# A change to a kernel

A Trainium2 kernel in Tile for eight cores. Each change is traced through the code before it is run; then its result is given, and at the end why.

## The inputs

From the reference program:

~~~python
D_MODEL = 1024
BATCH = 1
SEQ = 256
DEPTH = 2
GRID_W = 64
CTX_LEN = 256
MIX_W = D_MODEL // 2
N_BRANCH = 4
CHUNK = 128
GMLP_GROUPS = 4
GMLP_GD = MIX_W // GMLP_GROUPS
CONV_W = 31
MLSTM_HEADS = 4
MLSTM_DH = MIX_W // MLSTM_HEADS
QK_CONV = 3
POOL_WINDOWS = (2, 4, 8, 16)
POOL_GD = MIX_W // len(POOL_WINDOWS)
D_FF = 128 * ((8 * D_MODEL // 3 + 127) // 128)
ALPHA = (2 * DEPTH) ** 0.25
BETA = (8 * DEPTH) ** -0.25
LN_EPS = 1e-6
FFN_RES = 0.5
OFF_A = 0
OFF_B = OFF_A + 2 * MIX_W
OFF_C = OFF_B + 2 * MIX_W
OFF_C_GATES = OFF_C + 3 * MIX_W
OFF_C_O = OFF_C_GATES + 4 * MLSTM_HEADS
OFF_D = OFF_C_O + MIX_W
OFF_G = OFF_D + MIX_W
IN_COLS = OFF_G + N_BRANCH * D_MODEL
kernel_name = "hybrid_gated_branch_dit_trunk"
~~~

The reference program's inputs, by name, type and shape, before any split over the cores:

~~~text
x: bfloat16 [1, 256, 1024]
c: bfloat16 [1, 1024]
ctx: bfloat16 [1, 256, 1024]
c_ctx: bfloat16 [1024]
w_ada: bfloat16 [2, 1024, 9216]
b_ada: bfloat16 [2, 9216]
ln_g: bfloat16 [2, 3, 1024]
ln_b: bfloat16 [2, 3, 1024]
ffn_w_in: bfloat16 [2, 2, 1024, 5632]
ffn_w_out: bfloat16 [2, 2, 2816, 1024]
w_in: bfloat16 [2, 1024, 8720]
b_in: bfloat16 [2, 8720]
gmlp_ln_g: bfloat16 [2, 512]
gmlp_ln_b: bfloat16 [2, 512]
gmlp_ws: bfloat16 [2, 4, 128, 128]
gmlp_bs: bfloat16 [2, 4, 128]
conv_w: bfloat16 [2, 31, 512]
conv_b: bfloat16 [2, 512]
conv_ln_g: bfloat16 [2, 512]
conv_ln_b: bfloat16 [2, 512]
qk_conv_w: bfloat16 [2, 3, 1024]
mlstm_ln_g: bfloat16 [2, 512]
pool_w: bfloat16 [2, 4, 128, 128]
pool_scale: bfloat16 [2, 512]
w_branch: bfloat16 [2, 4, 512, 1024]
w_out: bfloat16 [2, 1024, 1024]
~~~

## The kernel

This version passes the check below. Parts that the changes do not touch are left out, as marked.

~~~python
import math
import ml_dtypes
import numpy as np
import concourse.bass as bass
import concourse.tile as tile
from concourse import mybir
D = 1024
NT = 256
KT = 8
FF = 352
MW = 512
WINDOWS = (2, 4, 8, 16)
ALPHA = 4.0 ** 0.25
EPS = 1e-6
OFF_A, OFF_B, OFF_C, OFF_GATES, OFF_CO, OFF_D, OFF_G = 0, 1024, 2048, 3584, 3600, 4112, 4624
BF, F32, I32 = mybir.dt.bfloat16, mybir.dt.float32, mybir.dt.int32
ACT = mybir.ActivationFunctionType
OP = mybir.AluOpType
GROUPS = [list(range(8))]
AXES = ("core_a", "core_b", "hbm")
BIG = 1e30
LP1, LP2, LP3 = 0.98745726, -0.40842432, 0.11465077
DEPTH = 4
FIRST = 15
def input_shard_spec():
    return {
        "x": (None, AXES, None),
        "ctx": (None, AXES, None),
        "ffn_w_out": (None, None, AXES, None),
        "w_branch": (None, None, None, AXES),
        "w_out": (None, AXES, None),
    }
def _pos_tables():
    quarter = D // 4
    t = np.arange(NT)
    r = (t // 64).astype(np.float32)
    col = (t % 64).astype(np.float32)
    freqs = np.exp(np.float32(-math.log(10000.0)) * np.arange(quarter, dtype=np.float32) / np.float32(quarter))
    er, ec = r[:, None] * freqs, col[:, None] * freqs
    pe = np.concatenate([np.sin(er), np.cos(er), np.sin(ec), np.cos(ec)], axis=-1).astype(np.float32)
    return np.ascontiguousarray(pe.reshape(8, 32, KT, 128).transpose(0, 3, 2, 1)).reshape(8, 128, 256)
def _core_tables():
    band = np.zeros((8, 192, 128), np.float32)
    inv = np.zeros((8, 128, 128), np.float32)
    mask = np.zeros((8, 128, 512), np.float32)
    flags = np.zeros((8, 128, 2), np.float32)
    s, t = np.arange(128)[:, None], np.arange(128)[None, :]
    for c in range(8):
# ... lines 49 to 51 left out
        for j in range(128):
            tt = hf * 128 + j
            a, b = max(tt - lo, 0), min(tt + hi + 1, NT)
            for q in range(a, b):
                o = q - hf * 128
                row = o if 0 <= o < 128 else (128 + o + 32 if o < 0 else 160 + o - 128)
                band[c, row, j] += 1.0
            band[c, j, j] -= b - a
            inv[c, :, j] = 1.0 / (b - a)
        for blk in range(2):
# ... lines 62 to 64 left out
        flags[c, :, 0], flags[c, :, 1] = hf, 1 - hf
    fmisc = np.concatenate([inv, flags], axis=2)
    return band, fmisc, mask
def kernel(tc: tile.TileContext, ins: dict, outs: list) -> None:
    nc = tc.nc
    V, S, T = nc.vector, nc.scalar, nc.tensor
    pid = nc.partition_id()
    grp = pid // 2
    hf = pid % 2
    band_np, fmisc_np, mask_np = _core_tables()
    bf = ml_dtypes.bfloat16
    pe_d = nc.inline_tensor(_pos_tables(), name="c_pe")
    band_d = nc.inline_tensor(band_np.astype(bf), name="c_band")
    fm_d = nc.inline_tensor(fmisc_np, name="c_fm")
    mask_d = nc.inline_tensor(mask_np.astype(bf), name="c_mask")
    identf_d = nc.inline_tensor(np.eye(128, dtype=np.float32), name="c_idf")
    sel = np.zeros((128, 258), np.float32)
    sel[0, 0:128] = 1.0
# ... lines 83 to 85 left out
    sel_d = nc.inline_tensor(sel, name="c_sel")
    from contextlib import ExitStack
    with ExitStack() as es:
        es.enter_context(tc.manual_schedule())
        cp = es.enter_context(tc.sbuf_pool(name="const", bufs=1))
        wp = es.enter_context(tc.sbuf_pool(name="wts", bufs=2))
        ap = es.enter_context(tc.sbuf_pool(name="act", bufs=1))
        pp = es.enter_context(tc.psum_pool(name="ps", bufs=1))
        cur = ["m"]
        def ps(shape, dt=F32):
            return pp.tile(shape, dt, name="ps", tag="ps" + cur[0], bufs={"c": 3, "x": 4, "m": 1}[cur[0]])
        def dma(out, in_):
            return nc.sync.dma_start(out=out, in_=in_)
        def adma(out, in_):
            return nc.scalar.dma_start(out=out, in_=in_)
        chain = []
        SYNC = mybir.DependencyInfo(mybir.DependencyClass.Sync, mybir.DependencyReason.DATA)
        def wdma(out, in_):
            i = nc.sync.dma_start(out=out, in_=in_)
            if len(chain) >= FIRST:
                tc.add_manual_dep(i.ins, chain[-DEPTH], SYNC, reason="load window")
            chain.append(i.ins.name)
            return i
        done = {}
        lab = {"c": "-", "x": "-", "m": "-"}
        now = {"c": 0.0, "x": 0.0, "m": 0.0}
        def fire(name):
            done[name] = now[cur[0]]
        def drive(procs):
            gens = dict(procs)
            waits = {}
            pe_free = 0.0
            while gens:
                ready = [st for st in gens if waits.get(st) is None or waits[st] in done]
                st = min(ready, key=lambda u: max(now[u], done.get(waits.get(u), 0.0)))
                if waits.get(st) is not None:
                    now[st] = max(now[st], done[waits[st]])
                    waits[st] = None
                cur[0] = st
                with nc.named_scope(lab[st]):
                    y = next(gens[st], None)
                if y is None:
                    del gens[st]
                    continue
                if isinstance(y, str):
                    waits[st] = y
                elif isinstance(y, tuple):
                    lat, pe = y
                    start = max(now[st], pe_free)
                    pe_free = start + pe
                    now[st] = start + lat
                else:
                    now[st] += y
        crow = cp.tile([16, 128], BF, name="crow")
        adma(crow[0:8, :], ins["c"][0, :].rearrange("(k p) -> k p", p=128))
        adma(crow[8:16, :], ins["c_ctx"][:].rearrange("(k p) -> k p", p=128))
        identf = cp.tile([128, 128], F32, name="identf")
        adma(identf[:], identf_d[:, :])
        ident = cp.tile([128, 128], BF, name="ident")
        V.tensor_copy(ident[:], identf[:])
        ada_w, ada_b = {}, {}
        def load_ada(l, s):
            w = wp.tile([128, KT, 384], BF, name="ada", tag="ada", bufs=2)
            for q in range(4):
                wdma(w[:, 2 * q:2 * q + 2, :], ins["w_ada"][l, 256 * q:256 * q + 256, bass.ds(pid * 384 + s * 3072, 384)].rearrange("(k p) c -> p k c", p=128))
            b = wp.tile([1, 384], BF, name="adab", tag="adab", bufs=2)
            adma(b[:], ins["b_ada"][l:l + 1, bass.ds(pid * 384 + s * 3072, 384)])
            ada_w[l, s], ada_b[l, s] = w, b
        load_ada(0, 0)
        xin = {}
        for st, nm in (("c", "ctx"), ("x", "x")):
            xt = ap.tile([32, 1024], BF, name="xin", tag="hs" + st)
            adma(xt[:], ins[nm][0, :, :])
            xin[st] = xt
        pe = ap.tile([128, 256], F32, name="pe", tag="xnx")
        adma(pe[:], pe_d[bass.ds(pid, 1), :, :].rearrange("o p f -> p (o f)"))
        ffw = {}
        def load_ffn(l, f):
            wi = wp.tile([128, KT, 2, FF], BF, name="ffi", tag="ffi")
            for h in range(2):
                for q in range(4):
                    wdma(wi[:, 2 * q:2 * q + 2, h, :],
                         ins["ffn_w_in"][l, f, 256 * q:256 * q + 256, bass.ds(pid * FF + h * 2816, FF)].rearrange("(k p) c -> p k c", p=128))
            wo = wp.tile([128, 3, 1024], BF, name="ffo", tag="ffo")
            for q in range(2):
                wdma(wo[:, q, :], ins["ffn_w_out"][l, f, 128 * q:128 * q + 128, :])
            wdma(wo[0:96, 2, :], ins["ffn_w_out"][l, f, 256:352, :])
            ffw[l, f] = (wi, wo)
        load_ffn(0, 0)
        ones_b = cp.tile([128, 128], BF, name="ones_b")
        V.memset(ones_b[:], 1.0)
        ones_f = cp.tile([128, 128], F32, name="ones_f")
        V.memset(ones_f[:], 1.0)
        mean_b = cp.tile([128, 128], BF, name="mean_b")
        V.memset(mean_b[:], 1.0 / 1024)
        zrow = cp.tile([33, 256], F32, name="zrow")
        V.memset(zrow[:], 0.0)
        sel_t = cp.tile([128, 258], F32, name="sel_t")
        adma(sel_t[:], sel_d[:, :])
        lnrow = cp.tile([96, 128], BF, name="lnrow")
        adma(lnrow[0:48, :], ins["ln_g"][:, :, :].rearrange("l s (t p) -> (l s t) p", p=128))
        adma(lnrow[48:96, :], ins["ln_b"][:, :, :].rearrange("l s (t p) -> (l s t) p", p=128))
        lnt = cp.tile([128, 2, 2, 3, 8], F32, name="lnt")
        lna = cp.tile([128, 2, 2, 3, 8], F32, name="lna")
        pt = ps([128, 96], BF)
        T.transpose(pt[:], lnrow[:], ident[0:96, 0:96])
        V.tensor_copy(lnt[:].rearrange("p a b c d -> p (a b c d)"), pt[:])
        V.tensor_scalar(lna[:].rearrange("p a b c d -> p (a b c d)"), pt[:], ALPHA, None, OP.mult)
        band = cp.tile([128, 2, 128], BF, name="band")
        fmisc = cp.tile([128, 130], F32, name="fmisc")
        maskt = cp.tile([128, 512], BF, name="maskt")
        inv_t = fmisc[:, 0:128]
        flag_l, flag_r = fmisc[:, 128:129], fmisc[:, 129:130]
        pt = ps([128, 16], BF)
        T.transpose(pt[:], crow[:], ident[0:16, 0:16])
        th = ap.tile([128, 16], F32, name="cth", tag="cth", bufs=1)
        S.activation(th[:], pt[:], ACT.Tanh, scale=0.5)
        cx = ap.tile([128, 16], F32, name="cx", tag="cx", bufs=1)
        V.scalar_tensor_tensor(cx[:], th[:], 1.0, pt[:], OP.add, OP.mult)
        scond = cp.tile([128, KT, 2], BF, name="scond")
        V.tensor_scalar(scond[:].rearrange("p k s -> p s k"), cx[:].rearrange("p (s k) -> p s k", s=2), 0.5, None, OP.mult)
        SI = {"x": 0, "c": 1}
        coll_n = [0]
        def collect(out_ap, in_ap, stream, **pat):
            with tc.collective(replica_groups=GROUPS, shared_outs=[out_ap], sems=1, stream=stream) as cc:
                inc = cc.remote_dma_broadcast_einops(out_ap, in_ap, remote_sem=cc.sems[0], **pat)
                cc.wait_inc(cc.sems[0], inc, acquire=[out_ap])
        mods = {}
        gvec = {}
        def make_mods(batch, nm):
            n = len(batch)
            send = cp.tile([128, n * 6], F32, name="msend" + nm)
            for bi, (l, s) in enumerate(batch):
                w, b = ada_w[l, s], ada_b[l, s]
                p = ps([128, 3, 2])
                for i in range(3):
                    for k in range(KT):
                        T.matmul(p[:, i, :], w[:, k, i * 128:(i + 1) * 128], scond[:, k, :], start=k == 0, stop=False)
                    T.matmul(p[:, i, :], b[0:1, i * 128:(i + 1) * 128], ones_b[0:1, 0:2], start=False, stop=True)
                V.tensor_copy(send[:, bi * 6:bi * 6 + 6], p[:].rearrange("p a b -> p (a b)"))
            recv = cp.tile([128, 8, n * 6], F32, name="mrecv" + nm)
            collect(recv[:], send[:], "m", repeat="R p f -> S p R f")
            for bi, (l, s) in enumerate(batch):
                m = cp.tile([128, 2, 24], F32, name=f"mods{l}{s}")
                V.tensor_copy(m[:].rearrange("p s (r i) -> p r i s", r=8), recv[:, :, bi * 6:bi * 6 + 6].rearrange("p r (i s) -> p r i s", s=2))
                mods[l, s] = m
                gv = cp.tile([128, 2, 8], F32, name=f"gv{l}{s}")
                V.tensor_scalar(gv[:], m[:, :, 16:24], 0.5, None, OP.mult)
                gvec[l, s] = gv
                V.tensor_scalar(m[:, :, 8:16], m[:, :, 8:16], 1.0, None, OP.add)
        make_mods([(0, 0)], "a")
        G1, B1 = {}, {}
        def make_aff(l, s, l2, s2):
            m = mods[l2, s2]
            g1 = cp.tile([128, 2, 8], F32, name=f"G1{l}{s}")
            b1 = cp.tile([128, 2, 8], F32, name=f"B1{l}{s}")
            lg = lnt[:, 0, l, s, :].unsqueeze(1).broadcast_to([128, 2, 8])
            lb = lnt[:, 1, l, s, :].unsqueeze(1).broadcast_to([128, 2, 8])
            V.tensor_tensor(g1[:], m[:, :, 8:16], lg, OP.mult)
            V.tensor_tensor(b1[:], m[:, :, 8:16], lb, OP.mult)
            V.tensor_tensor(b1[:], b1[:], m[:, :, 0:8], OP.add)
            G1[l, s], B1[l, s] = g1, b1
        hT = {}
        for st in "cx":
            h = cp.tile([128, KT, 320], BF, name=f"hT{st}")
# ... lines 251 to 253 left out
        def gather_h(st, hm):
            h = hT[st]
            collect(h[:, :, 32:288], hm[:], st, repeat="R p k f -> S p k (R f)")
            return h
        ha = {}
        hcur = {}
        for st in "cx":
            pt = ps([128, 8, 32], BF)
            for k in range(KT):
                T.transpose(pt[:, k, :], xin[st][:, k * 128:(k + 1) * 128], ident[0:32, 0:32])
            z = ap.tile([128, 8, 32], F32, name="z0", tag="z" + st)
            if st == "x":
                V.tensor_tensor(z[:].rearrange("p a b -> p (a b)"), pt[:].rearrange("p a b -> p (a b)"), pe[:], OP.add)
            else:
                V.tensor_copy(z[:], pt[:])
            hm = ap.tile([128, 8, 32], BF, name="hm", tag="hm" + st)
            m = mods[0, 0]
            for k in range(KT):
                V.tensor_scalar(hm[:, k, :], z[:, k, :], m[:, SI[st], 8 + k:9 + k], m[:, SI[st], k:k + 1], OP.mult, OP.add)
            h_al = ap.tile([128, 8, 32], F32, name="ha", tag="ha" + st)
            S.activation(h_al[:], z[:], ACT.Copy, scale=ALPHA)
            ha[st] = h_al
            hcur[st] = gather_h(st, hm)
        mxw = {}
        UC = {"k": OFF_C + 512, "v": OFF_C + 1024, "q": OFF_C, "o": OFF_CO, "u": OFF_A, "av": OFF_A + 512,
              "Ba": OFF_B, "Bg": OFF_B + 512, "D": OFF_D}
        UN = list(UC)
        RT, RB = {}, {}
        nrow = 0
        for nm, n in (("bin", 7), ("binod", 2), ("binG", 4), ("conv_b", 1), ("gmlp_bs", 1), ("gmlp_ln_g", 1), ("gmlp_ln_b", 1),
                      ("conv_ln_g", 1), ("conv_ln_b", 1), ("mlstm_ln_g", 1), ("pool_scale", 1), ("qw", 3), ("kw", 3), ("conv_w", 31)):
            RB[nm] = nrow
            for l in range(2):
                for i in range(n):
                    RT[nm, l, i] = nrow
                    nrow += 1
        vrow = cp.tile([nrow, 128], BF, name="vrow")
        BINROW = {"u": ("bin", 0), "av": ("bin", 1), "Ba": ("bin", 2), "Bg": ("bin", 3), "q": ("bin", 4), "k": ("bin", 5), "v": ("bin", 6),
                  "o": ("binod", 0), "D": ("binod", 1)}
        gm = cp.tile([128, 2, 2, 128], BF, name="gm")
        wg16 = cp.tile([128, 2, KT, 16], BF, name="wg16")
        bg16 = cp.tile([1, 2, 16], BF, name="bg16")
        def load_small():
            gs = bass.ds(grp * 128, 128)
            def rows(nm, n):
                return vrow[RB[nm]:RB[nm] + 2 * n, :]
            for l in range(2):
                b = ins["b_in"][l:l + 1, :]
                for nm, off, n, st_ in (("bin", 0, 7, 512), ("binod", OFF_CO, 2, 512)):
                    dst = vrow[RT[nm, l, 0]:RT[nm, l, 0] + n, :]
                    adma(dst, b[:, off:off + n * st_].rearrange("o (n c) -> (o n) c", c=st_)[:, gs])
                adma(vrow[RT["binG", l, 0]:RT["binG", l, 0] + 4, :], b[:, OFF_G:OFF_G + 4096].rearrange("o (n c) -> (o n) c", c=1024)[:, bass.ds(pid * 128, 128)])
            for nm in ("gmlp_ln_g", "gmlp_ln_b", "conv_ln_g", "conv_ln_b", "mlstm_ln_g", "pool_scale", "conv_b"):
                adma(rows(nm, 1), ins[nm][:, gs])
            adma(rows("gmlp_bs", 1), ins["gmlp_bs"][:, bass.ds(grp, 1), :].rearrange("a b c -> (a b) c"))
            for l in range(2):
                adma(vrow[RT["qw", l, 0]:RT["qw", l, 0] + 3, :], ins["qk_conv_w"][l, :, gs])
                adma(vrow[RT["kw", l, 0]:RT["kw", l, 0] + 3, :], ins["qk_conv_w"][l, :, bass.ds(grp * 128 + 512, 128)])
                adma(vrow[RT["conv_w", l, 0]:RT["conv_w", l, 0] + 31, :], ins["conv_w"][l, :, gs])
                adma(gm[:, l, 0, :], ins["gmlp_ws"][l, bass.ds(grp, 1), :, :].rearrange("a b c -> (a b) c"))
                adma(gm[:, l, 1, :], ins["pool_w"][l, bass.ds(grp, 1), :, :].rearrange("a b c -> (a b) c"))
                adma(wg16[:, l], ins["w_in"][l, :, OFF_GATES:OFF_GATES + 16].rearrange("(k p) c -> p k c", p=128))
            adma(bg16[:], ins["b_in"][:, OFF_GATES:OFF_GATES + 16].rearrange("(o l) c -> o l c", o=1))
            adma(band[:, 0, :], band_d[bass.ds(pid, 1), 0:128, :].rearrange("o p f -> p (o f)"))
            adma(band[0:64, 1, :], band_d[bass.ds(pid, 1), 128:192, :].rearrange("o p f -> p (o f)"))
            adma(fmisc[:], fm_d[bass.ds(pid, 1), :, :].rearrange("o p f -> p (o f)"))
            adma(maskt[:], mask_d[bass.ds(pid, 1), :, :].rearrange("o p f -> p (o f)"))
        vec = cp.tile([128, nrow], F32, name="vec")
        vh = cp.tile([128, nrow], F32, name="vh")
        def prep_vectors():
            pt = ps([128, nrow], BF)
            T.transpose(pt[:], vrow[:], ident[0:nrow, 0:nrow])
            V.tensor_copy(vec[:], pt[:])
            V.tensor_scalar(vh[:], pt[:], 0.5, None, OP.mult)
        def vcol(tab, nm, l, i=0):
            r = RT[nm, l, i]
            return tab[:, r:r + 1]
        def bcol(tab, u, l):
            nm, i = BINROW[u]
            return vcol(tab, nm, l, i)
        def add_row(out, nm, l, i, n):
            r = RT[nm, l, i]
            T.matmul(out, ident[0:nrow, r:r + 1].broadcast_to([nrow, n]), vrow[:], start=False, stop=True)
        def load_mixer_big(l):
            d = mxw[l] = {}
            w = wp.tile([128, KT, 9, 128], BF, name="wmix", tag="wmix", bufs=1)
            for i, u in enumerate(UN):
                for q in range(2):
                    wdma(w[:, 4 * q:4 * q + 4, i, :], ins["w_in"][l, 512 * q:512 * q + 512, bass.ds(grp * 128 + UC[u], 128)].rearrange("(k p) c -> p k c", p=128))
                d[u] = w[:, :, i, :]
            wG = wp.tile([128, KT, 4, 128], BF, name="wG", tag="wG", bufs=1)
            for i in range(4):
                for q in range(2):
                    wdma(wG[:, 4 * q:4 * q + 4, i, :], ins["w_in"][l, 512 * q:512 * q + 512, bass.ds(pid * 128 + (OFF_G + i * 1024), 128)].rearrange("(k p) c -> p k c", p=128))
            wb = wp.tile([128, 16, 128], BF, name="wb", tag="wb", bufs=1)
            for q in range(4):
                wdma(wb[:, 4 * q:4 * q + 4, :], ins["w_branch"][l, q, :, :].rearrange("(g p) c -> p g c", p=128))
            wo = wp.tile([128, 1024], BF, name="wo", tag="wo", bufs=1)
            wdma(wo[:], ins["w_out"][l, :, :])
            d.update(wG=wG, wb=wb, wo=wo)
        prepd = {}
        def prep_mixer(l):
            d = prepd[l] = {}
            dg = wp.tile([128, 37, 128], BF, name="dg", tag="dg", bufs=1)
            for i in range(37):
                col = vcol(vh, "conv_w", l, i) if i < 31 else vcol(vec, "qw", l, i - 31) if i < 34 else vcol(vec, "kw", l, i - 34)
                V.tensor_scalar(dg[:, i, :], ident[:], col, None, OP.mult)
                if i % 6 == 5:
                    yield 1.0
            pw = ps([128, 128], BF)
            T.transpose(pw[:], gm[:, l, 0, :], ident[:])
            wsT = wp.tile([128, 128], BF, name="wsT", tag="wsT")
            V.tensor_copy(wsT[:], pw[:])
            pr = ps([1, 3, 128])
            T.matmul(pr[:, 0, :], ones_b[:, 0:1], wsT[:], start=True, stop=True)
            T.matmul(pr[:, 1, :], vcol(vec, "gmlp_bs", l), identf[:], start=True, stop=True)
            T.matmul(pr[:, 2, :], vcol(vec, "gmlp_ln_b", l), identf[:], start=True, stop=True)
            prow = wp.tile([1, 3, 128], F32, name="prow", tag="prow", bufs=1)
            V.tensor_scalar(prow[:, 0:2, :], pr[:, 0:2, :], 0.5, None, OP.mult)
            V.tensor_copy(prow[:, 2, :], pr[:, 2, :])
            pT = ps([128, 128])
            T.matmul(pT[:], prow[:, 2, :], prow[:, 0, :], start=True, stop=False)
            T.matmul(pT[:], ones_f[0:1, :], prow[:, 1, :], start=False, stop=True)
            Tt = wp.tile([128, 128], F32, name="Tt", tag="Tt")
            V.tensor_copy(Tt[:], pT[:])
            wg4 = wp.tile([128, KT, 4], BF, name="wg4", tag="wg4")
            V.tensor_copy(wg4[:], wg16[:, l].rearrange("p k (t h) -> p k t h", h=4)[:, :, :, bass.ds(grp, 1)].rearrange("p k t o -> p k (t o)"))
            bg4 = wp.tile([1, 4], BF, name="bg4", tag="bg4")
            V.tensor_copy(bg4[:], bg16[:, l].rearrange("p (t h) -> p t h", h=4)[:, :, bass.ds(grp, 1)].rearrange("p t o -> p (t o)"))
            d.update(dg=dg, wsT=wsT, Tt=Tt, wg4=wg4, bg4=bg4)
        def rsqrt(v, shape, tag):
            si = ap.tile(shape, I32, name="rs_i", tag="rsi" + tag)
            V.tensor_scalar(si[:], v.bitcast(I32), 1, -1, OP.logical_shift_right, OP.bitwise_xor)
            y = ap.tile(shape, I32, name="rs_y", tag="rsy" + tag)
            V.tensor_scalar_add_int(y[:], si[:], 0x5F3759DF + 1)
            r = y[:].bitcast(F32)
            for it in range(3):
                a = ap.tile(shape, F32, name="rs_a", tag="rsa" + tag)
                V.scalar_tensor_tensor(a[:], r, -0.5, r, OP.mult, OP.mult)
                V.tensor_tensor(a[:], a[:], v, OP.mult)
                o = ap.tile(shape, F32, name="rs_o", tag=f"rso{it}" + tag)
                V.scalar_tensor_tensor(o[:], a[:], 1.5, r, OP.add, OP.mult)
                r = o[:]
            return r
        def out_and_scatter(st, lhs_list, rhs_list, gv):
            yp = ap.tile([128, 8, 8, 32], BF, name="yp", tag="yp" + st, bufs=1)
# ... lines 400 to 414 left out
            rc = ap.tile([128, 8, 256], BF, name="rc", tag="rc" + st)
# ... lines 416 to 418 left out
        def ffn(l, f, st):
# ... lines 420 to 423 left out
            hid = ap.tile([128, 3, 256], BF, name="hid", tag="hid" + st)
            for ct in range(3):
# ... lines 426 to 430 left out
                t = ap.tile([128, 256], F32, name="ft", tag="ft" + st, bufs=1)
# ... lines 432 to 439 left out
        def ln_own(l, s, st, final=False):
# ... lines 441 to 446 left out
            z = ap.tile([128, 8, 32], F32, name="z", tag="z" + st)
            V.tensor_tensor(z[:], p[:], ha[st][:], OP.add)
            zz = ap.tile([128, 8, 2, 32], BF, name="zz", tag="zz" + st)
# ... lines 450 to 455 left out
            mean = ap.tile([128, 32], F32, name="mean", tag="mean" + st)
            V.tensor_copy(mean[:], q[:, 0, :])
            var = ap.tile([128, 32], F32, name="var", tag="var" + st)
# ... lines 459 to 465 left out
            hm = ap.tile([128, 8, 32], BF, name="hm", tag="hm" + st)
# ... lines 467 to 480 left out
            h_al = ap.tile([128, 8, 32], F32, name="ha", tag="ha" + st)
# ... lines 482 to 486 left out
        for st in "cx":
            for dd, nm in ((rowA, "A"), (rowB, "B"), (rowM, "M")):
                dd[st] = cp.tile([33, 256], F32, name=f"row{nm}{st}")
                V.memset(dd[st][:], 0.0)
        Lr, Fr = {}, {}
        for st in "cx":
            for dd, nm in ((Lr, "L"), (Fr, "F")):
                dd[st] = cp.tile([128, 2, 33], F32, name=f"gr{nm}{st}")
                V.memset(dd[st][:], 0.0)
        vext, acol, kTt = {}, {}, {}
        for st in "cx":
            vext[st] = cp.tile([128, 2, 129], BF, name="vext" + st)
            V.memset(vext[st][:, :, 128:129], 1.0)
            acol[st] = cp.tile([128, 2, 2], F32, name="acol" + st)
            kTt[st] = cp.tile([128, 256], BF, name="kT" + st)
        kpre = {}
        for st in "cx":
            kpre[st] = cp.tile([128, 258], BF, name="kpre" + st)
            V.memset(kpre[st][:, 0:1], 0.0)
            V.memset(kpre[st][:, 257:258], 0.0)
        def silu_from(psrc, dst, n):
            t = ap.tile([128, n], F32, name="sl", tag="sl" + cur[0])
            S.activation(t[:], psrc, ACT.Tanh, scale=0.5)
            V.scalar_tensor_tensor(dst, t[:], 1.0, psrc, OP.add, OP.mult)
        def token_ln(src, dst, mean, rstd):
            V.tensor_scalar(dst, src, mean, rstd, OP.subtract, OP.mult)
        def gelu2(src, n, tag):
            x = ap.tile([128, n], F32, name="gx", tag="gx" + cur[0])
            V.tensor_copy(x[:], src)
            t = ap.tile([128, n], F32, name="gt", tag="gt" + cur[0])
            S.activation(t[:], src, ACT.Square)
            V.tensor_scalar(t[:], t[:], 0.044715, 1.0, OP.mult, OP.add)
            V.tensor_tensor(t[:], t[:], x[:], OP.mult)
            S.activation(t[:], t[:], ACT.Tanh, scale=math.sqrt(2.0 / math.pi))
            o = ap.tile([128, n], F32, name="go", tag="go" + tag)
            V.scalar_tensor_tensor(o[:], t[:], 1.0, x[:], OP.add, OP.mult)
            return o
        def log1p01(e, shape, tag):
            y = ap.tile(shape, F32, name="ly", tag="ly" + tag)
# ... lines 526 to 528 left out
            ex = ap.tile(shape, F32, name="lx", tag="lx" + tag)
            S.activation(ex[:], y[:], ACT.Exp)
            a = ap.tile(shape, F32, name="lna", tag="lna" + tag)
# ... lines 532 to 537 left out
        def mixer(l, st, full=True):
# ... lines 539 to 549 left out
            e = ap.tile([128, 2, 2], F32, name="ge", tag="ge" + st)
# ... lines 551 to 555 left out
            if full:
                hs = ap.tile([128, KT, 192], BF, name="hs", tag="hs" + st, bufs=1)
# ... lines 558 to 567 left out
            A, B, M = rowA[st], rowB[st], rowM[st]
            def transposes():
                for c in range(2):
                    T.transpose(rp[:, 0, c * 128:(c + 1) * 128], lr[:, c, :], identf[:])
                    T.transpose(rp[:, 1, c * 128:(c + 1) * 128], fr[:, c, :], identf[:])
            def scans():
                bi = [0.0, 0.0] if prev is None else [rowB[prev][0:1, 255:256], rowB[prev][32:33, 0:1]]
                mi = [0.0, 0.0] if prev is None else [rowM[prev][0:1, 255:256], rowM[prev][32:33, 0:1]]
                V.tensor_tensor_scan(B[0:1, :], rp[0:1, 1, :], zrow[0:1, :], bi[0], OP.add, OP.add)
                V.tensor_tensor_scan(B[32:33, ::-1], rp[32:33, 1, ::-1], zrow[32:33, :], bi[1], OP.add, OP.add)
                V.tensor_tensor(A[:], rp[:, 0, :], B[:], OP.subtract)
                V.tensor_tensor_scan(M[0:1, :], A[0:1, :], A[0:1, :], mi[0], OP.max, OP.max)
                V.tensor_tensor_scan(M[32:33, ::-1], A[32:33, ::-1], A[32:33, ::-1], mi[1], OP.max, OP.max)
                fire(f"scan{l}{st}")
            def acols():
                ac = ps([128, 2, 2])
                for c in range(2):
                    T.matmul(ac[:, c, :], A[:, c * 128:(c + 1) * 128], sel_t[0:33, 256:258], start=True, stop=True)
                V.tensor_copy(acol[st][:], ac[:])
            def kconv():
                k2 = ps([128, 256])
                for j in range(3):
                    T.matmul(k2[:], d["dg"][:, 34 + j, :], kpre[st][:, j:j + 256], start=j == 0, stop=j == 2)
                silu_from(k2[:], kTt[st][:], 256)
            def values():
                vp = ps([128, 2, 128])
                for c in range(2):
                    for k in range(KT):
                        T.matmul(vp[:, c, :], h[:, k, 32 + 128 * c:160 + 128 * c], d["v"][:, k, :], start=k == 0, stop=False)
                    add_row(vp[:, c, :], "bin", l, 6, 128)
                S.activation(vext[st][:, :, 0:128], vp[:], ACT.Copy)
# ... lines 599 to 611 left out
            qp = ap.tile([128, 130], BF, name="qp", tag="qp" + st)
# ... lines 613 to 624 left out
            t = ap.tile([128, 158], F32, name="bt", tag="gt" + st)
# ... lines 626 to 630 left out
            a = ap.tile([128, 158], BF, name="ba", tag="ba" + st)
# ... lines 632 to 641 left out
            stat = ap.tile([128, 4], F32, name="stat", tag="stat" + st)
            def stats_of(t, col):
                bs = ap.tile([128, 6], F32, name="bs", tag="bs" + st)
                V.bn_stats(bs[:], t)
                V.bn_aggr(stat[:, col:col + 2], bs[:])
                V.scalar_tensor_tensor(stat[:, col + 1:col + 2], stat[:, col:col + 1], stat[:, col:col + 1], stat[:, col + 1:col + 2], OP.mult, OP.add)
# ... lines 648 to 651 left out
            cv = ap.tile([128, 128], F32, name="cv", tag="cv" + st)
            v2 = gelu2(pv[:], 128, "v" + st)
            S.activation(cv[:], pc[:], ACT.Copy)
            vg = ap.tile([128, 128], F32, name="vg", tag="vg" + st)
# ... lines 656 to 658 left out
            srecv = ap.tile([128, 8, 4], F32, name="srecv", tag="srecv" + st)
# ... lines 660 to 664 left out
            qT = ap.tile([128, 128], BF, name="qT", tag="qT" + st)
# ... lines 666 to 670 left out
            Mo = ap.tile([33, 128], F32, name="Mo", tag="Mo" + st)
            V.tensor_scalar(Mo[:], M[:, bass.ds(hf * 128, 128)], -1.0, None, OP.mult)
            No = ap.tile([33, 128], F32, name="No", tag="No" + st)
# ... lines 674 to 677 left out
            ub = ap.tile([128, 128], F32, name="ub", tag="ub" + st)
# ... lines 679 to 681 left out
            en = ap.tile([128, 2], F32, name="en", tag="en" + st)
# ... lines 683 to 691 left out
            E = ap.tile([128, 2, nb, 128], BF, name="E", tag="E" + st, bufs=1)
# ... lines 693 to 714 left out
            ot = ap.tile([128, 128], F32, name="ot", tag="ot" + st)
            S.activation(ot[:], po[:], ACT.Tanh, scale=0.5, bias=bcol(vh, "o", l))
            P = E
# ... lines 718 to 721 left out
            g = ap.tile([128, 4, 256], BF, name="gates", tag="gates" + st, bufs=1)
            def gate_half(i2):
                p = ps([128, 2, 256])
                for j in range(2):
                    i = 2 * i2 + j
                    for k in range(KT):
                        T.matmul(p[:, j, :], d["wG"][:, k, i, :], h[:, k, 32:288], start=k == 0, stop=k == KT - 1)
                for j in range(2):
                    i = 2 * i2 + j
                    S.activation(g[:, i, :], p[:, j, :], ACT.Tanh, scale=0.5, bias=vcol(vh, "binG", l, i))
# ... lines 732 to 740 left out
            den = ap.tile([128, 2], F32, name="den", tag="den" + st)
# ... lines 742 to 744 left out
            hh = ap.tile([128, 128], F32, name="hh", tag="hh" + st)
            V.tensor_scalar(hh[:], hps[:, 0, 0:128], den[:, 0:1], None, OP.mult)
            V.scalar_tensor_tensor(hh[:], hps[:, 1, 0:128], den[:, 1:2], hh[:], OP.mult, OP.add)
            bs = ap.tile([128, 6], F32, name="hbs", tag="hbs" + st)
            V.bn_stats(bs[:], hh[:])
            mv = ap.tile([128, 2], F32, name="hmv", tag="hmv" + st)
            V.bn_aggr(mv[:], bs[:])
            var = ap.tile([128, 1], F32, name="hvar", tag="hvar" + st)
            V.tensor_scalar(var[:], mv[:, 1:2], EPS, None, OP.add)
            rs = rsqrt(var[:], [128, 1], "h" + st)
            hn = ap.tile([128, 128], BF, name="hn", tag="hn" + st)
# ... lines 756 to 760 left out
            ysend = ap.tile([128, 4, 128], BF, name="ysend", tag="ysend" + st)
            hl = ap.tile([128, KT, 64], BF, name="hl", tag="hl", bufs=1)
# ... lines 763 to 770 left out
            pd = ap.tile([128, 2, 128], BF, name="pd", tag="pd" + st)
            S.activation(pd[:, 0, :], p[:, 0, :], ACT.Copy)
            S.activation(pd[0:64, 1, :], p[0:64, 1, :], ACT.Copy)
            sm = ap.tile([128, 4], F32, name="sm", tag="sm" + st)
            V.tensor_reduce(sm[:].unsqueeze(2), srecv[:].rearrange("p (g h) f -> p h f g", h=2)[:, bass.ds(hf, 1), :, :].rearrange("p o f g -> p (o f) g"), mybir.AxisListType.X, OP.add)
            V.tensor_scalar(sm[:], sm[:], 0.25, None, OP.mult)
            var = ap.tile([128, 2], F32, name="svar", tag="svar" + st)
# ... lines 778 to 781 left out
            vn = ap.tile([128, 128], BF, name="vn", tag="vn" + st)
            token_ln(vg[:], vn[:], sm[:, 0:1], rs[:, 0:1])
            cn = ap.tile([128, 128], BF, name="cn", tag="cn" + st)
            token_ln(cv[:], cn[:], sm[:, 2:3], rs[:, 1:2])
            yield 1.3, 1.3
            q = ps([128, 128])
            T.matmul(q[:], pd[:, 0, :], band[:, 0, :], start=True, stop=False)
            T.matmul(q[:], pd[0:64, 1, :], band[0:64, 1, :], start=False, stop=True)
            dd = ap.tile([128, 128], BF, name="dd", tag="dd" + st)
            V.tensor_tensor(dd[:], q[:], inv_t, OP.mult)
            p3 = ps([128, 2, 128], BF)
            T.transpose(p3[:, 0, :], hn[:], ident[:])
            T.transpose(p3[:, 1, :], cn[:], ident[:])
            V.tensor_tensor(ysend[:, 2, :], p3[:, 0, :], ot[:], OP.mult)
            xh = ap.tile([128, 128], F32, name="xh", tag="xh" + st)
            V.tensor_scalar(xh[:], p3[:, 1, :], vcol(vh, "conv_ln_g", l), vcol(vh, "conv_ln_b", l), OP.mult, OP.add)
            t2 = ap.tile([128, 128], F32, name="th", tag="ot" + st)
            S.activation(t2[:], xh[:], ACT.Tanh)
            o = ps([128, 2, 128])
            T.matmul(o[:, 0, :], vn[:], d["wsT"][:], start=True, stop=True)
            T.matmul(o[:, 1, :], gm[:, l, 1, :], dd[:], start=True, stop=True)
            S.activation(ysend[:, 3, :], o[:, 1, :], ACT.Copy, scale=vcol(vec, "pool_scale", l))
            zt = ap.tile([128, 128], F32, name="zt", tag="zt" + st)
            V.scalar_tensor_tensor(zt[:], o[:, 0, :], vcol(vh, "gmlp_ln_g", l), d["Tt"][:], OP.mult, OP.add)
            V.tensor_tensor(ysend[:, 0, :], zt[:], u2[:], OP.mult)
            V.scalar_tensor_tensor(ysend[:, 1, :], t2[:], 1.0, xh[:], OP.add, OP.mult)
            ya = ap.tile([128, 8, 4, 128], BF, name="ya", tag="ya", bufs=1)
# ... lines 809 to 817 left out
            acc = ap.tile([128, 4, 256], F32, name="acc", tag="acc", bufs=1)
# ... lines 819 to 826 left out
            mg = ap.tile([128, 256], BF, name="mg", tag="mg" + st)
            V.tensor_tensor(mg[:], acc[:, 0, :], acc[:, 1, :], OP.add)
            yield 3.5, 1.8
            out_and_scatter(st, [d["wo"][:]], [mg[:]], gvec[l, 1])
            fire(f"mixed{l}{st}")
            yield 5.0, 1.0
        def stream_c():
            yield 0.0
            yield from ffn(0, 0, "c")
            yield from ln_own(0, 0, "c")
            yield from mixer(0, "c")
            yield from ln_own(0, 1, "c")
            yield from ffn(0, 1, "c")
            yield from ln_own(0, 2, "c")
            yield from ffn(1, 0, "c")
            yield from ln_own(1, 0, "c")
            yield "mixed0x"
            yield from mixer(1, "c", full=False)
        def stream_x():
            yield 0.0
            yield from ffn(0, 0, "x")
            yield from ln_own(0, 0, "x")
            yield from mixer(0, "x")
            yield from ln_own(0, 1, "x")
            yield from ffn(0, 1, "x")
            yield from ln_own(0, 2, "x")
            yield from ffn(1, 0, "x")
            yield from ln_own(1, 0, "x")
            yield from mixer(1, "x")
            yield from ln_own(1, 1, "x")
            yield from ffn(1, 1, "x")
            yield from ln_own(1, 2, "x", final=True)
            lab["x"] = "tail"
            yield 0.0
            fo = hcur["x"]
            pt = ps([32, 8, 128], BF)
            for k in range(KT):
                T.transpose(pt[:, k, :], fo[:, k, :], ident[:])
            ft = ap.tile([32, 1024], BF, name="fin", tag="hsx", bufs=1)
            V.tensor_copy(ft[:], pt[:].rearrange("p a b -> p (a b)"))
            fall = wp.tile([32, 8, 1024], BF, name="fall", tag="wmix", bufs=1)
            collect(fall[:], ft[:], "x", repeat="R p f -> S p R f")
            dma(outs[0][0, :, :].rearrange("(r p) f -> p r f", p=32), fall[:])
        def at(t):
            return max(0.0, t - now["m"])
        def stream_m():
            lab["m"] = "mod"
            load_small()
            load_ada(0, 1)
            load_mixer_big(0)
            load_ada(0, 2)
            load_ffn(0, 1)
            load_ada(1, 0)
            load_ffn(1, 0)
            yield at(5.0)
            make_mods([(0, 1)], "b")
            make_aff(0, 0, 0, 1)
            yield at(9.0)
            prep_vectors()
            yield from prep_mixer(0)
            fire("prep0")
            yield at(30.0)
            make_mods([(0, 2)], "c")
            make_aff(0, 1, 0, 2)
            load_ada(1, 1)
            yield at(50.0)
            make_mods([(1, 0)], "d")
            make_aff(0, 2, 1, 0)
            load_ada(1, 2)
            yield "mixed0c"
            yield "mixed0x"
            load_mixer_big(1)
            load_ffn(1, 1)
            yield 3.0
            make_mods([(1, 1)], "e")
            make_aff(1, 0, 1, 1)
            yield from prep_mixer(1)
            fire("prep1")
            yield 40.0
            make_mods([(1, 2)], "f")
            make_aff(1, 1, 1, 2)
        now["x"] = 11.0
        now["c"] = 2.0
        drive([("c", stream_c()), ("x", stream_x()), ("m", stream_m())])
~~~

## The check

Each version is built for the chip and then run in the instruction-level simulator with its race detector on. The run must end, and the outputs must be finite and agree with the reference within bounds. A version can fail by a data race, a semaphore race, a deadlock, NaN or inf, wrong values, a read of memory that it has not written, or a refusal by the build. The simulator fills memory that was never written with NaN and refuses most reads of bytes that still belong to an earlier tile. Tile gives a tile its slot at its first write; tiles of one tag take their slots in the order in which the code first writes them, while other ready work may be reordered; a deadlock over slots is found when the kernel is built.

## Change 1, to the kernel above

~~~diff
--- before.py
+++ after.py
@@ -136,22 +136,25 @@
                     now[st] = start + lat
                 else:
                     now[st] += y
+        identf = cp.tile([128, 128], F32, name="identf")
+        adma(identf[:], identf_d[:, :])
         crow = cp.tile([16, 128], BF, name="crow")
         adma(crow[0:8, :], ins["c"][0, :].rearrange("(k p) -> k p", p=128))
         adma(crow[8:16, :], ins["c_ctx"][:].rearrange("(k p) -> k p", p=128))
-        identf = cp.tile([128, 128], F32, name="identf")
-        adma(identf[:], identf_d[:, :])
         ident = cp.tile([128, 128], BF, name="ident")
         V.tensor_copy(ident[:], identf[:])
-        ada_w, ada_b = {}, {}
+        ada_w = {}
         def load_ada(l, s):
             w = wp.tile([128, KT, 384], BF, name="ada", tag="ada", bufs=2)
             for q in range(4):
                 wdma(w[:, 2 * q:2 * q + 2, :], ins["w_ada"][l, 256 * q:256 * q + 256, bass.ds(pid * 384 + s * 3072, 384)].rearrange("(k p) c -> p k c", p=128))
-            b = wp.tile([1, 384], BF, name="adab", tag="adab", bufs=2)
-            adma(b[:], ins["b_ada"][l:l + 1, bass.ds(pid * 384 + s * 3072, 384)])
-            ada_w[l, s], ada_b[l, s] = w, b
+            ada_w[l, s] = w
         load_ada(0, 0)
+        lnrow = cp.tile([114, 128], BF, name="lnrow")
+        adma(lnrow[0:48, :], ins["ln_g"][:, :, :].rearrange("l s (t p) -> (l s t) p", p=128))
+        adma(lnrow[48:96, :], ins["ln_b"][:, :, :].rearrange("l s (t p) -> (l s t) p", p=128))
+        adma(lnrow[96:114, :].rearrange("(a i) p -> a i p", i=3),
+             ins["b_ada"][:, :].rearrange("l (s q) -> (l s) q", q=3072)[:, bass.ds(pid * 384, 384)].rearrange("a (i p) -> a i p", p=128))
         xin = {}
         for st, nm in (("c", "ctx"), ("x", "x")):
             xt = ap.tile([32, 1024], BF, name="xin", tag="hs" + st)
@@ -182,15 +185,14 @@
         V.memset(zrow[:], 0.0)
         sel_t = cp.tile([128, 258], F32, name="sel_t")
         adma(sel_t[:], sel_d[:, :])
-        lnrow = cp.tile([96, 128], BF, name="lnrow")
-        adma(lnrow[0:48, :], ins["ln_g"][:, :, :].rearrange("l s (t p) -> (l s t) p", p=128))
-        adma(lnrow[48:96, :], ins["ln_b"][:, :, :].rearrange("l s (t p) -> (l s t) p", p=128))
         lnt = cp.tile([128, 2, 2, 3, 8], F32, name="lnt")
         lna = cp.tile([128, 2, 2, 3, 8], F32, name="lna")
-        pt = ps([128, 96], BF)
-        T.transpose(pt[:], lnrow[:], ident[0:96, 0:96])
-        V.tensor_copy(lnt[:].rearrange("p a b c d -> p (a b c d)"), pt[:])
-        V.tensor_scalar(lna[:].rearrange("p a b c d -> p (a b c d)"), pt[:], ALPHA, None, OP.mult)
+        pt = ps([128, 114], BF)
+        T.transpose(pt[:], lnrow[:], ident[0:114, 0:114])
+        V.tensor_copy(lnt[:].rearrange("p a b c d -> p (a b c d)"), pt[:, 0:96])
+        V.tensor_scalar(lna[:].rearrange("p a b c d -> p (a b c d)"), pt[:, 0:96], ALPHA, None, OP.mult)
+        adab = cp.tile([128, 2, 3, 3], F32, name="adab")
+        V.tensor_copy(adab[:].rearrange("p a b c -> p (a b c)"), pt[:, 96:114])
         band = cp.tile([128, 2, 128], BF, name="band")
         fmisc = cp.tile([128, 130], F32, name="fmisc")
         maskt = cp.tile([128, 512], BF, name="maskt")
@@ -204,76 +206,6 @@
         V.scalar_tensor_tensor(cx[:], th[:], 1.0, pt[:], OP.add, OP.mult)
         scond = cp.tile([128, KT, 2], BF, name="scond")
         V.tensor_scalar(scond[:].rearrange("p k s -> p s k"), cx[:].rearrange("p (s k) -> p s k", s=2), 0.5, None, OP.mult)
-        SI = {"x": 0, "c": 1}
-        coll_n = [0]
-        def collect(out_ap, in_ap, stream, **pat):
-            with tc.collective(replica_groups=GROUPS, shared_outs=[out_ap], sems=1, stream=stream) as cc:
-                inc = cc.remote_dma_broadcast_einops(out_ap, in_ap, remote_sem=cc.sems[0], **pat)
-                cc.wait_inc(cc.sems[0], inc, acquire=[out_ap])
-        mods = {}
-        gvec = {}
-        def make_mods(batch, nm):
-            n = len(batch)
-            send = cp.tile([128, n * 6], F32, name="msend" + nm)
-            for bi, (l, s) in enumerate(batch):
-                w, b = ada_w[l, s], ada_b[l, s]
-                p = ps([128, 3, 2])
-                for i in range(3):
-                    for k in range(KT):
-                        T.matmul(p[:, i, :], w[:, k, i * 128:(i + 1) * 128], scond[:, k, :], start=k == 0, stop=False)
-                    T.matmul(p[:, i, :], b[0:1, i * 128:(i + 1) * 128], ones_b[0:1, 0:2], start=False, stop=True)
-                V.tensor_copy(send[:, bi * 6:bi * 6 + 6], p[:].rearrange("p a b -> p (a b)"))
-            recv = cp.tile([128, 8, n * 6], F32, name="mrecv" + nm)
-            collect(recv[:], send[:], "m", repeat="R p f -> S p R f")
-            for bi, (l, s) in enumerate(batch):
-                m = cp.tile([128, 2, 24], F32, name=f"mods{l}{s}")
-                V.tensor_copy(m[:].rearrange("p s (r i) -> p r i s", r=8), recv[:, :, bi * 6:bi * 6 + 6].rearrange("p r (i s) -> p r i s", s=2))
-                mods[l, s] = m
-                gv = cp.tile([128, 2, 8], F32, name=f"gv{l}{s}")
-                V.tensor_scalar(gv[:], m[:, :, 16:24], 0.5, None, OP.mult)
-                gvec[l, s] = gv
-                V.tensor_scalar(m[:, :, 8:16], m[:, :, 8:16], 1.0, None, OP.add)
-        make_mods([(0, 0)], "a")
-        G1, B1 = {}, {}
-        def make_aff(l, s, l2, s2):
-            m = mods[l2, s2]
-            g1 = cp.tile([128, 2, 8], F32, name=f"G1{l}{s}")
-            b1 = cp.tile([128, 2, 8], F32, name=f"B1{l}{s}")
-            lg = lnt[:, 0, l, s, :].unsqueeze(1).broadcast_to([128, 2, 8])
-            lb = lnt[:, 1, l, s, :].unsqueeze(1).broadcast_to([128, 2, 8])
-            V.tensor_tensor(g1[:], m[:, :, 8:16], lg, OP.mult)
-            V.tensor_tensor(b1[:], m[:, :, 8:16], lb, OP.mult)
-            V.tensor_tensor(b1[:], b1[:], m[:, :, 0:8], OP.add)
-            G1[l, s], B1[l, s] = g1, b1
-        hT = {}
-        for st in "cx":
-            h = cp.tile([128, KT, 320], BF, name=f"hT{st}")
-            V.memset(h[:, :, 0:32], 0.0)
-            V.memset(h[:, :, 288:320], 0.0)
-            hT[st] = h
-        def gather_h(st, hm):
-            h = hT[st]
-            collect(h[:, :, 32:288], hm[:], st, repeat="R p k f -> S p k (R f)")
-            return h
-        ha = {}
-        hcur = {}
-        for st in "cx":
-            pt = ps([128, 8, 32], BF)
-            for k in range(KT):
-                T.transpose(pt[:, k, :], xin[st][:, k * 128:(k + 1) * 128], ident[0:32, 0:32])
-            z = ap.tile([128, 8, 32], F32, name="z0", tag="z" + st)
-            if st == "x":
-                V.tensor_tensor(z[:].rearrange("p a b -> p (a b)"), pt[:].rearrange("p a b -> p (a b)"), pe[:], OP.add)
-            else:
-                V.tensor_copy(z[:], pt[:])
-            hm = ap.tile([128, 8, 32], BF, name="hm", tag="hm" + st)
-            m = mods[0, 0]
-            for k in range(KT):
-                V.tensor_scalar(hm[:, k, :], z[:, k, :], m[:, SI[st], 8 + k:9 + k], m[:, SI[st], k:k + 1], OP.mult, OP.add)
-            h_al = ap.tile([128, 8, 32], F32, name="ha", tag="ha" + st)
-            S.activation(h_al[:], z[:], ACT.Copy, scale=ALPHA)
-            ha[st] = h_al
-            hcur[st] = gather_h(st, hm)
         mxw = {}
         UC = {"k": OFF_C + 512, "v": OFF_C + 1024, "q": OFF_C, "o": OFF_CO, "u": OFF_A, "av": OFF_A + 512,
               "Ba": OFF_B, "Bg": OFF_B + 512, "D": OFF_D}
@@ -318,6 +250,76 @@
             adma(band[0:64, 1, :], band_d[bass.ds(pid, 1), 128:192, :].rearrange("o p f -> p (o f)"))
             adma(fmisc[:], fm_d[bass.ds(pid, 1), :, :].rearrange("o p f -> p (o f)"))
             adma(maskt[:], mask_d[bass.ds(pid, 1), :, :].rearrange("o p f -> p (o f)"))
+        load_small()
+        SI = {"x": 0, "c": 1}
+        coll_n = [0]
+        def collect(out_ap, in_ap, stream, **pat):
+            with tc.collective(replica_groups=GROUPS, shared_outs=[out_ap], sems=1, stream=stream) as cc:
+                inc = cc.remote_dma_broadcast_einops(out_ap, in_ap, remote_sem=cc.sems[0], **pat)
+                cc.wait_inc(cc.sems[0], inc, acquire=[out_ap])
+        mods = {}
+        gvec = {}
+        def make_mods(batch, nm):
+            n = len(batch)
+            send = cp.tile([128, n * 6], F32, name="msend" + nm)
+            for bi, (l, s) in enumerate(batch):
+                w = ada_w[l, s]
+                p = ps([128, 3, 2])
+                for i in range(3):
+                    for k in range(KT):
+                        T.matmul(p[:, i, :], w[:, k, i * 128:(i + 1) * 128], scond[:, k, :], start=k == 0, stop=k == KT - 1)
+                V.tensor_tensor(send[:, bi * 6:bi * 6 + 6].rearrange("p (a b) -> p a b", b=2), p[:], adab[:, l, s, :].unsqueeze(2).broadcast_to([128, 3, 2]), OP.add)
+            recv = cp.tile([128, 8, n * 6], F32, name="mrecv" + nm)
+            collect(recv[:], send[:], "m", repeat="R p f -> S p R f")
+            for bi, (l, s) in enumerate(batch):
+                m = cp.tile([128, 2, 24], F32, name=f"mods{l}{s}")
+                V.tensor_copy(m[:].rearrange("p s (r i) -> p r i s", r=8), recv[:, :, bi * 6:bi * 6 + 6].rearrange("p r (i s) -> p r i s", s=2))
+                mods[l, s] = m
+                gv = cp.tile([128, 2, 8], F32, name=f"gv{l}{s}")
+                V.tensor_scalar(gv[:], m[:, :, 16:24], 0.5, None, OP.mult)
+                gvec[l, s] = gv
+                V.tensor_scalar(m[:, :, 8:16], m[:, :, 8:16], 1.0, None, OP.add)
+        make_mods([(0, 0)], "a")
+        G1, B1 = {}, {}
+        def make_aff(l, s, l2, s2):
+            m = mods[l2, s2]
+            g1 = cp.tile([128, 2, 8], F32, name=f"G1{l}{s}")
+            b1 = cp.tile([128, 2, 8], F32, name=f"B1{l}{s}")
+            lg = lnt[:, 0, l, s, :].unsqueeze(1).broadcast_to([128, 2, 8])
+            lb = lnt[:, 1, l, s, :].unsqueeze(1).broadcast_to([128, 2, 8])
+            V.tensor_tensor(g1[:], m[:, :, 8:16], lg, OP.mult)
+            V.tensor_tensor(b1[:], m[:, :, 8:16], lb, OP.mult)
+            V.tensor_tensor(b1[:], b1[:], m[:, :, 0:8], OP.add)
+            G1[l, s], B1[l, s] = g1, b1
+        hT = {}
+        for st in "cx":
+            h = cp.tile([128, KT, 320], BF, name=f"hT{st}")
+            V.memset(h[:, :, 0:32], 0.0)
+            V.memset(h[:, :, 288:320], 0.0)
+            hT[st] = h
+        def gather_h(st, hm):
+            h = hT[st]
+            collect(h[:, :, 32:288], hm[:], st, repeat="R p k f -> S p k (R f)")
+            return h
+        ha = {}
+        hcur = {}
+        for st in "cx":
+            pt = ps([128, 8, 32], BF)
+            for k in range(KT):
+                T.transpose(pt[:, k, :], xin[st][:, k * 128:(k + 1) * 128], ident[0:32, 0:32])
+            z = ap.tile([128, 8, 32], F32, name="z0", tag="z" + st)
+            if st == "x":
+                V.tensor_tensor(z[:].rearrange("p a b -> p (a b)"), pt[:].rearrange("p a b -> p (a b)"), pe[:], OP.add)
+            else:
+                V.tensor_copy(z[:], pt[:])
+            hm = ap.tile([128, 8, 32], BF, name="hm", tag="hm" + st)
+            m = mods[0, 0]
+            for k in range(KT):
+                V.tensor_scalar(hm[:, k, :], z[:, k, :], m[:, SI[st], 8 + k:9 + k], m[:, SI[st], k:k + 1], OP.mult, OP.add)
+            h_al = ap.tile([128, 8, 32], F32, name="ha", tag="ha" + st)
+            S.activation(h_al[:], z[:], ACT.Copy, scale=ALPHA)
+            ha[st] = h_al
+            hcur[st] = gather_h(st, hm)
         vec = cp.tile([128, nrow], F32, name="vec")
         vh = cp.tile([128, nrow], F32, name="vh")
         def prep_vectors():
@@ -871,25 +873,25 @@
             return max(0.0, t - now["m"])
         def stream_m():
             lab["m"] = "mod"
-            load_small()
             load_ada(0, 1)
             load_mixer_big(0)
             load_ada(0, 2)
             load_ffn(0, 1)
+            yield at(23.0)
+            prep_vectors()
+            yield at(26.0)
+            make_mods([(0, 1)], "b")
+            make_aff(0, 0, 0, 1)
+            yield from prep_mixer(0)
+            fire("prep0")
+            yield at(50.0)
             load_ada(1, 0)
             load_ffn(1, 0)
-            yield at(5.0)
-            make_mods([(0, 1)], "b")
-            make_aff(0, 0, 0, 1)
-            yield at(9.0)
-            prep_vectors()
-            yield from prep_mixer(0)
-            fire("prep0")
-            yield at(30.0)
+            yield at(62.0)
             make_mods([(0, 2)], "c")
             make_aff(0, 1, 0, 2)
             load_ada(1, 1)
-            yield at(50.0)
+            yield at(90.0)
             make_mods([(1, 0)], "d")
             make_aff(0, 2, 1, 0)
             load_ada(1, 2)
@@ -905,6 +907,6 @@
             yield 40.0
             make_mods([(1, 2)], "f")
             make_aff(1, 1, 1, 2)
-        now["x"] = 11.0
-        now["c"] = 2.0
+        now["x"] = 27.0
+        now["c"] = 18.0
         drive([("c", stream_c()), ("x", stream_x()), ("m", stream_m())])
~~~

### Trace

1. The diff in order.
 - `identf` and its load move ahead of `crow`.
 - The `wp` tag `adab` goes, with its [1,384] loads. `load_ada` keeps only `ada`.
 - `lnrow` grows from 96 to 114 partitions, moves up, and gets a third DMA from `b_ada` into rows 96:114.
 - The transpose into `pt` becomes [128,114] in tag `psm`. `lnt` and `lna` read columns 0:96, and the new `adab` [128,2,3,3] reads 96:114.
 - The block from `SI` to the first gathers moves below the definition of `load_small`, which is now called there.
 - `make_mods` drops the bias matmul, closes its group at k=7, and adds `adab` with `V.tensor_tensor`.
 - `stream_m` is retimed: `prep_vectors` at 23, batch b at 26, the (1,0) loads after 50, batch c at 62, batch d at 90. Starts are c=18 and x=27.

2. `identf` is still loaded before `V.tensor_copy(ident[:], identf[:])`. Both loads sit on the ACT queue and neither reads the other's bytes. The copy depends on the tile's write, not on queue position. Nothing more hangs on this hunk.

3. Does the bias reach the right rows? `b_ada` is viewed as `l (s q) -> (l s) q` with q=3072, giving 6 rows. The slice starts at pid*384 and is 384 long, ending at most at 7*384+384=3072, so it stays inside a row. Splitting by p=128 gives [6,3,128]. Row 96 holds (l0,s0,i0), row 98 (l0,s0,i2), row 104 (l0,s2,i2), and row 113 (l1,s2,i2). After the transpose, column 96+9l+3s+i is `adab[:, l, s, i]`. The removed bias used pid*384+s*3072+i*128+p, which is the same element.

4. Is the destination pattern legal for a DMA? `lnrow[96:114, :].rearrange("(a i) p -> a i p", i=3)` has dim a stepping 3 partitions (count 6), dim i stepping 1 partition (count 3), and 128 elements. The Trainium skill's DMA page warns that an SBUF-side pattern whose non-leading dim steps whole partitions builds and runs, but is mis-addressed because the partition comes from dim 0 only. Taken as written, only partitions 96, 99, 102, 105, 108 and 111 would be named. Indices i=1,2 would run 256 and 512 bytes along the same partition, past the 256-byte row. Rows 97 and 98 would then be unwritten when the transpose reads all 114 rows.

5. Two facts bear on step 4. First, a and i form one uniform progression: 3a+i covers 96..113 with no gap, so the destination equals [row,18],[1,128], and collapsing dims a and i gives a legal dim 0 of 18 partitions. The page's example, `(k p) f -> p k f`, cannot be collapsed this way. Second, the source steps 3072, 128 and 1, which pairs with that element order. The printed lines do not show whether the dims are merged before descriptors are formed. On flat indexing the bytes are exactly those of step 3. This remains the main exposure and is not closed by a printed line.

6. Who writes every byte the transpose reads? Rows 0:48, 48:96 and 96:114 have three DMAs, all ahead of `T.transpose(pt[:], lnrow[:], ident[0:114, 0:114])`. `ident` is 128 square. The output is 114 bf16, or 228 bytes, inside one bank, with even length and unit step. VectorE reads of bf16 PSUM at byte 192 are element-aligned. The next `psm` tile takes the single slot after the three readers have finished.

7. Does the shorter group in `make_mods` close? For i=0, k=0 starts and k=7 stops; i=1 and i=2 follow in other columns of the same bank. The start of i=1 clears bits, not data, and i=0 receives no further add. The old `start=False` bias matmul is gone along with its operand. No orphan reader of `ada_b` or of the old `b` is printed.

8. The new add reads `p` [128,3,2] from PSUM and `adab[:, l, s, :]` widened to [128,3,2] from SBUF, and writes [128,3,2] of `send`. That is one PSUM input, fp32 throughout, all at partition 0. `send` columns stay ordered (i s), as the later rearrange expects. `adab` is written before `make_mods([(0, 0)], "a")`.

9. Is any name used before definition? `load_small()` uses `vrow`, `RB`, `RT`, `gm`, `wg16`, `bg16`, `band`, `fmisc` and `maskt`; all are created above the call. nrow is 2*58=116, under 128. `prep_vectors` follows later, so its source rows have writers.

10. Do the `ada` slots still turn over? (0,0) takes slot 0 and (0,1) slot 1. (0,2) takes slot 0 after batch a. (1,0) takes slot 1, now issued after batch b, its reader. (1,1) comes after c, and (1,2) after d. The readers being awaited do not need the loads queued behind them, so no ring forms.

11. The load window: `load_ada(0,0)` makes 4 and `load_ffn(0,0)` 8+3=11, total 15=`FIRST`. Afterwards each load waits on the fourth one back, always earlier on the same queue. `ffi` has two slots. `load_ffn(1,0)` reuses the (0,0) slot after both streams' first FFN, whose inputs are already loaded or come from batch a.

12. Are the host dictionaries filled in time? `G1[0,0]` appears at 26, with stream c starting at 18. The gap grows from 3 to 8. Batch c goes from 28 after c's start to 44, and batch d from 48 to 72. Readers lie in `ffn` and `ln_own`, partly left out, so their yields are not guessed. The printed mixer tail alone advances 1.3, 3.5 and 5.0 and has many stages before it, and prep0 still fires after batch b. No printed line shows a lookup coming first.

13. Space: `wp` loses two one-row tiles and `cp` gains a 72-byte-wide tile; `lnrow` keeps its 256-byte width. The growth is negligible.

14. Weighing: arithmetic, PSUM grouping, slots, queues and names hold. The riskiest new access is the [6,3,128] destination of the `b_ada` load. If taken literally it leaves partition 97 unwritten and the transpose meets it first. Its uniform 18-partition progression names exactly the rows later read, which favours a clean run, though the hardware warning keeps the doubt large. The forecast is a narrow pass.

Verdict before the run: it passes the check (chance of passing: 57 in 100).

### Result

The version read memory that it had not written, or went out of bounds.

~~~text
concourse.bass_interp.WorkerFailure: Worker process crashed during simulation: 1 (exit code 1), 3 (exit code 1), 4 (exit code 1), 5 (exit code 1), 7 (exit code 1), 8 (exit code 1)
Worker 1 raised ValueError: lnrow_127: access pattern [[384, 6], [1, 384]] at element offset 12288, with 2-byte elements, spans bytes [0, 768) of each partition, counted from the tensor's first byte there, but the tensor's bytes there are [0, 256). On trn2 a run past the end does not wrap into the next partition: it lands on whatever is allocated after the tensor in the same one. Keep the access inside the tensor, or allocate one tensor that covers the whole range
(The other workers' errors are in this exception's `raised`, and on stderr.)
~~~

## Trying a fix

Step 4 found this fault. The message's offset 12288 is row 96 times 128, step 384 is three rows, and [1, 384] is `i` and `p` merged: 768 bytes against a 256-byte row. Each load needs consecutive partitions in dim 0; six of them keep the column order.

~~~diff
--- before.py
+++ after.py
@@ -154,6 +154,8 @@
         adma(lnrow[0:48, :], ins["ln_g"][:, :, :].rearrange("l s (t p) -> (l s t) p", p=128))
         adma(lnrow[48:96, :], ins["ln_b"][:, :, :].rearrange("l s (t p) -> (l s t) p", p=128))
-        adma(lnrow[96:114, :].rearrange("(a i) p -> a i p", i=3),
-             ins["b_ada"][:, :].rearrange("l (s q) -> (l s) q", q=3072)[:, bass.ds(pid * 384, 384)].rearrange("a (i p) -> a i p", p=128))
+        for l in range(2):
+            for s in range(3):
+                r = 96 + 9 * l + 3 * s
+                adma(lnrow[r:r + 3, :], ins["b_ada"][l, bass.ds(pid * 384 + s * 3072, 384)].rearrange("(i p) -> i p", p=128))
         xin = {}
         for st, nm in (("c", "ctx"), ("x", "x")):
~~~

Each load now names three consecutive partitions with dim 0 and 128 elements along each, so no run leaves its row; together they fill 96 to 113 in the order that `adab` reads. Five more loads on the ACT queue add no space. The simulation had started, so the retimed lookups and slots already survived the build. What remains is a later race or wrong value that the early stop hid, such as in the moved collectives. Chance of passing: 87 in 100.

The patched version passed the check.

The run confirms that the six loads fill rows 96:114 legally and that the retimed, moved code passes; it was not run on a chip. The patch cures the fault, gives up only the single load of all six bias slices, and leaves no printed load with the same slip. "Each load needs consecutive partitions in dim 0" is too strict: the message objects to the run of 768 bytes, not to dim 0's step of three rows. What the rule bars is a later dim that steps whole partitions or a run past the row's end.

## Why change 1 failed

The rule is the one on the Trainium skill's DMA page: on the SBUF side only dim 0 chooses the partition, and a later dim runs on along the same row. Before the change each bias load filled a one-partition tile, and the loads of `ln_g` and `ln_b` stepped rows with dim 0 alone.

On a chip the data would go wrong: bytes 256 to 767 would land on whatever follows `lnrow` in those six partitions, and 12 of the 18 rows would stay unwritten.

The trace in hindsight. Step 5 went wrong. It set aside step 4's warning with "collapsing dims a and i gives a legal dim 0 of 18 partitions" and "On flat indexing the bytes are exactly those of step 3". Flat indexing is the very reading that the skill page says the hardware does not follow, and no printed line performs that merge.

The code showed more. In the flat pattern [384,6],[128,3],[1,128] the arithmetic fits both neighbouring pairs, so arithmetic on the destination alone did not choose a with i. The source is contiguous over i and p, but its step at a is 3072, not 3*128, so there i with p is the only pair that merges.

Step 6 built on step 5 when it counted rows 96:114 as written by the third DMA. Step 14 kept the doubt and even ranked the failure, yet turned it into a narrow pass. Its order was also off: the check refused the DMA's own access, not the transpose's read of partition 97. The patched version's pass bears out the trace's row mapping in step 3, which was never the weak point.

To carry over. When a DMA's SBUF side is a rearranged or hand-built view, check that only dim 0 steps partitions and that each remaining run fits the row's bytes; a uniform flat progression over two partition dims does not make it legal.
